# A change to a kernel

A Trainium2 kernel in raw Bass for eight cores. Each change is traced through the code before it is run; then its result is given, and at the end why.

## The inputs

From the reference program:

~~~python
D_MODEL = 1024
BATCH = 1
SEQ = 2048
DEPTH = 1
CHUNK = 64
N_MIXERS = 4
EXPAND = 2
D_INNER = EXPAND * D_MODEL
EPS = 1e-6
CONV_K = 31
FOX_HEAD_DIM = 128
FOX_HEADS = D_INNER // FOX_HEAD_DIM
QUERY_BLOCK = 128
GLA_HEADS = 4
GLA_KEY_DIM = D_INNER // 2
GLA_DK = GLA_KEY_DIM // GLA_HEADS
GLA_DV = D_INNER // GLA_HEADS
GLA_GATE_RANK = 16
GLA_GATE_NORM = 16.0
LRU_CONV_K = 4
LRU_BLOCKS = 16
LRU_BLOCK_W = D_INNER // LRU_BLOCKS
LRU_C = 8.0
kernel_name = "hybrid_interleaved_conv_fox_gla_rglru"
_drawn_inputs = setup_inputs
def setup_inputs(seed: int = 0) -> dict:
    key = jax.random.key(seed)
    ks = iter(jax.random.split(key, 40))
    f32 = jnp.float32
    def nrm(shape, scale):
        return jax.random.normal(next(ks), shape, f32) * scale
    def gain(shape):
        return 1.0 + nrm(shape, 0.01)
    n0, n1, n2, n3 = _count(0), _count(1), _count(2), _count(3)
    E, D = D_INNER, D_MODEL
    a0 = jax.random.uniform(next(ks), (n3, E), f32, 0.9, 0.999)
    s = a0 ** (1.0 / LRU_C)
    lam = jnp.log(s) - jnp.log1p(-s)
    return {
        "x": nrm((BATCH, SEQ, D), 1.0),
        "norm_g": gain((DEPTH, D)),
        "final_g": gain((D,)),
        "conv_w_in": nrm((n0, D, 3 * E), D ** -0.5),
        "conv_w_dw": nrm((n0, CONV_K, E), CONV_K ** -0.5),
        "conv_b_dw": nrm((n0, E), 0.02),
        "conv_ln_g": gain((n0, E)),
        "conv_ln_b": nrm((n0, E), 0.02),
        "conv_w_out": nrm((n0, E, D), E ** -0.5),
        "fox_w_in": nrm((n1, D, 4 * E + FOX_HEADS), D ** -0.5),
        "fox_b_f": 2.0 + nrm((n1, FOX_HEADS), 0.5),
        "fox_w_out": nrm((n1, E, D), E ** -0.5),
        "gla_w_in": nrm((n2, D, 2 * GLA_KEY_DIM + 2 * E), D ** -0.5),
        "gla_w_g1": nrm((n2, D, GLA_GATE_RANK), D ** -0.5),
        "gla_w_g2": nrm((n2, GLA_GATE_RANK, GLA_KEY_DIM), GLA_GATE_RANK ** -0.5),
        "gla_b_g": nrm((n2, GLA_KEY_DIM), 0.02),
        "gla_gn_g": gain((n2, GLA_DV)),
        "gla_w_out": nrm((n2, E, D), E ** -0.5),
        "lru_w_in": nrm((n3, D, 2 * E), D ** -0.5),
        "lru_w_conv": nrm((n3, LRU_CONV_K, E), LRU_CONV_K ** -0.5),
        "lru_b_conv": nrm((n3, E), 0.02),
        "lru_w_a": nrm((n3, LRU_BLOCKS, LRU_BLOCK_W, LRU_BLOCK_W), LRU_BLOCK_W ** -0.5),
        "lru_b_a": nrm((n3, E), 0.02),
        "lru_w_x": nrm((n3, LRU_BLOCKS, LRU_BLOCK_W, LRU_BLOCK_W), LRU_BLOCK_W ** -0.5),
        "lru_b_x": nrm((n3, E), 0.02),
        "lru_lam": lam,
        "lru_w_out": nrm((n3, E, D), E ** -0.5),
    }
def setup_inputs(seed=0):
    import zlib
    import numpy as np
    out = dict(_drawn_inputs(seed))
    spreads = {}
    factors = {'norm_g': 24.663,
     'final_g': 200.0,
     'conv_b_dw': 46.43,
     'conv_ln_g': 200.0,
     'conv_ln_b': 129.333}
    for name, (base, spread) in spreads.items():
        noise = np.random.default_rng([zlib.crc32(name.encode()), seed]).standard_normal(out[name].shape)
        drawn = base * np.exp(spread * noise) if base else spread * noise
        out[name] = __import__('jax').numpy.asarray(drawn.astype(out[name].dtype))
    for name, factor in factors.items():
        out[name] = (out[name] * factor).astype(out[name].dtype)
    return out
~~~

## The kernel

This version passes the check below. Parts that the changes do not touch are left out, as marked.

~~~python
from contextlib import ExitStack
import concourse.bass as bass
from concourse import mybir
CORES = 8
P = 128
SEQ = 2048
D = 1024
E = 2048
TAPS = 31
EPS = 1e-6
BLOCKS = E // P
PAIRS = BLOCKS // 2
KD = D // P
TOK = SEQ // CORES
TILES = TOK // P
PAD = 32
T = PAD + TOK
FIRST = PAD - (TAPS - 1)
X_PIECES = 4
KX = KD // X_PIECES
XC = 96
X_COLS = T // XC
BANK = 512
PART_A, PART_B, PART_G = 0, 1, 2
GATES_AFTER_PAIR = (0, 1, 1, 1, 1, 1, 1, 1)
ACT_TAPS = (14,) * 8
DVE_TAPS = tuple(TAPS - taps for taps in ACT_TAPS)
ADDS = tuple(taps // 2 for taps in ACT_TAPS)
ACT_STEP, DVE_STEP = 3.7, 3.7
LOOK = 6
HEAD_SPLITS = 3
RAW, SPLIT, PROD, PACC, SQ, UBANKS = 10, 5, 3, 6, 3, 4
BY_BLOCK = (0,)
LO_BY_DMA_FROM = 2
SPLIT_B = (3, 5, 7, 9, 11, 13, 15)
LATE = 3
RSTD_AT = 1, 1
OUT_FIRST = 3
SHIFT_PAIRS = 1
CENTER_PAIRS = 2
MERGE_AT = 8
TOTAL_PAIRS = 7
TOTALS_AT = (12, 16, 20)
SQUARES_AT = (1, 3, 5)
Y_GROUPS = [(0, 1), (1, 2)] + [(c, c + 2) for c in range(2, BLOCKS, 2)]
LAST_K = 4
Y_LO_1 = 10
WARM = 9, 5, 5, 4, 1
X_BC_K = 4
def chunk_order():
    order, gates = [(PART_G, 0)], iter(range(1, BLOCKS))
    for p in range(PAIRS):
        for blk in (2 * p, 2 * p + 1):
            order += [(PART_B, blk), (PART_A, blk)]
        order += [(PART_G, next(gates)) for _ in range(GATES_AFTER_PAIR[p])]
    return order + [(PART_G, blk) for blk in gates]
ORDER = chunk_order()
N_IN = len(ORDER)
N_ALL = N_IN + BLOCKS
AT = {chunk: i for i, chunk in enumerate(ORDER)}
def is_full(i):
    if i >= N_IN:
        return False
    kind, blk = ORDER[i]
    return kind == PART_G or kind == PART_B and blk not in SPLIT_B
FULL = [is_full(i) for i in range(N_ALL)]
RAW_GATES = 1 + sum(GATES_AFTER_PAIR[:PAIRS - 1])
def nth_split(i):
    return i - sum(FULL[:i])
SPLIT_CHUNKS = [i for i in range(N_ALL) if not FULL[i]]
def lo_on_dve(i):
    return i >= N_IN or ORDER[i][0] == PART_B or ORDER[i][1] < LO_BY_DMA_FROM
def nth_lo(i):
    return sum(lo_on_dve(j) == lo_on_dve(i) for j in SPLIT_CHUNKS if j < i)
def lo_slot_use(i):
    n = nth_split(i)
    return sum(not lo_on_dve(j) and (nth_split(j) - n) % SPLIT == 0 for j in SPLIT_CHUNKS if j < i) + 1
LAST_SPLIT_IN = max(i for i in SPLIT_CHUNKS if i < N_IN)
def out_after_y(g):
    return [k for k in (2 * g, 2 * g + 1) if OUT_FIRST <= k < BLOCKS]
TAP, MERGE, CENTER, TOTAL_C, TOTAL_S = "tap", "merge", "center", "total_c", "total_s"
def totals_at(p, n):
    steps = []
    if p == CENTER_PAIRS + 1 and n in TOTALS_AT:
        steps.append((TOTAL_C, TOTALS_AT.index(n)))
    if p > CENTER_PAIRS + 1 and p - 1 < TOTAL_PAIRS and n == TOTALS_AT[0]:
        steps.append((TOTAL_C, p - 1))
    if p == CENTER_PAIRS + 2 and n in SQUARES_AT:
        steps.append((TOTAL_S, SQUARES_AT.index(n)))
    if p > CENTER_PAIRS + 2 and p - 2 < TOTAL_PAIRS and n == SQUARES_AT[0]:
        steps.append((TOTAL_S, p - 2))
    return [(what, q, 0, side) for what, q in steps for side in range(2)]
def couples_of(p):
    if p in BY_BLOCK:
        return [(j, s) for s in range(2) for j in range(ADDS[p])]
    return [(j, s) for j in range(ADDS[p]) for s in range(2)]
def adds_of(p):
    if p in BY_BLOCK:
        return [(j, s) for s in range(2) for j in range(1, ADDS[p] + 1)]
    return [(j, 1) for j in range(1, ADDS[p] + 1)]
def add_side(p, s):
    return s if p in BY_BLOCK else 1
COUPLES = [(p, j, s) for p in range(PAIRS) for j, s in couples_of(p)]
COUPLE_AT = {couple: n for n, couple in enumerate(COUPLES)}
ADD_ORDER = [(p, j, s) for p in range(PAIRS) for j, s in adds_of(p)]
ADD_AT = {add: n for n, add in enumerate(ADD_ORDER)}
FILLS = [(p, j, s) for p, j, s in ADD_ORDER if j < ADDS[p]]
FILL_AT = {fill: n for n, fill in enumerate(FILLS)}
def conv_order():
    order = []
    for p in range(PAIRS):
        for n in range(2 * DVE_TAPS[p]):
            order.append((TAP, p, n // 2, n % 2))
            order += totals_at(p, n)
            if p and n == MERGE_AT:
                order += [(MERGE, p - 1, 0, side) for side in range(2)]
            if p == CENTER_PAIRS and n > MERGE_AT and (n - MERGE_AT) % 3 == 0 and (n - MERGE_AT) // 3 <= CENTER_PAIRS:
                order.append((CENTER, (n - MERGE_AT) // 3 - 1, 0, 0))
    return order + [(TOTAL_S, q, 0, side) for q in range(PAIRS - 2, TOTAL_PAIRS) for side in range(2)]
CONV = conv_order()
LAST_MERGES = [(MERGE, PAIRS - 1, 0, side) for side in range(2)]
TAPS_AND_MERGES = len(CONV)
CONV += LAST_MERGES
CONV_AT = {step: n for n, step in enumerate(CONV)}
def paced(count, budget, ready, fixed, cost):
    done, until, left = 0, [], 0.0
    for step in range(N_IN):
        left = min(left, 0.0) + budget - fixed(step)
        while done < count and left > 0 and ready(done) <= step:
            done, left = done + 1, left - cost
        until.append(done)
    return until
def split_next(step):
    return not FULL[step + LOOK] and lo_on_dve(step + LOOK)
def act_ready(n):
    p, _, s = COUPLES[n // 2]
    return AT[PART_A, 2 * p + add_side(p, s)] + (1 if p in (0, PAIRS - 1) else 2)
ACT_UNTIL = paced(2 * len(COUPLES), ACT_STEP, act_ready,
                  lambda i: 0.95 * (not FULL[i + LOOK]) * (1 if lo_on_dve(i + LOOK) else 2) + 0.28 * (ORDER[i][0] != PART_A), 0.41)
def adds_ready(products):
    done = 0
    while done < len(ADD_ORDER):
        p, j, side = ADD_ORDER[done]
        if 2 * COUPLE_AT[p, min(j, ADDS[p] - 1), side] + 2 > products:
            break
        done += 1
    return done
def dve_ready(n):
    what, p, _, _ = CONV[n]
    if what == MERGE:
        return next((i + 2 for i in range(N_IN) if ACT_UNTIL[i] >= 2 * COUPLE_AT[p, ADDS[p] - 1, 1] + 2), N_IN)
    return AT[PART_A, 2 * p + 1] + 1
DVE_UNTIL = paced(TAPS_AND_MERGES, DVE_STEP, dve_ready,
                  lambda i: 1.14 * split_next(i) + 0.37 * (ORDER[i][0] == PART_A), 0.40)
def step_of(n):
    return next((i for i in range(N_IN) if DVE_UNTIL[i] > n), N_IN)
def centered_at(p):
    return CONV_AT[(CENTER, p, 0, 0) if p < CENTER_PAIRS else (MERGE, p, 0, 1)]
SHIFT_STEP = step_of(CONV_AT[MERGE, SHIFT_PAIRS - 1, 0, 1]) + 1
SQUARE_STEP = [max(step_of(centered_at(p)) + 1, step_of(centered_at(0)) + 1 + p) for p in range(PAIRS)]
assert all(FULL[N_IN - LATE:N_IN]) and all(N_IN + k in SPLIT_CHUNKS for k in range(BLOCKS))
assert SHIFT_STEP + 2 <= step_of(CONV_AT[TAP, CENTER_PAIRS, 0, 0]) < N_IN
def conv_block_kernel(nc, xT, x_rows, ident_in, vec_in, w_dw, final_g, w_in, w_out, out):
    f32, f32r = mybir.dt.float32, mybir.dt.float32r
    ALU, ACT = mybir.AluOpType, mybir.ActivationFunctionType
    ctx = ExitStack()
    with ctx:
        base = 16512
        used = [base]
        def place(name, cols, dtype, at=None):
            if at is None:
                at = used[0]
                used[0] = at + 4 * cols
            return nc.alloc_sbuf_tensor_at(name, [P, cols], dtype, offset=at)
# ... lines 175 to 179 left out
        w_raw = place("w_raw", RAW * D, f32)
        w_hi = place("w_hi", SPLIT * D, f32r)
        w_lo = place("w_lo", SPLIT * D, f32r)
# ... lines 183 to 209 left out
        y_lo_2 = place("y_lo_2", (BLOCKS - Y_LO_1) * TOK, f32r, act_at)
        assert BLOCKS + Y_LO_1 <= 3 * KD * T // TOK and (BLOCKS - Y_LO_1) * TOK <= KD * T
        rows = place("rows", TILES * D, f32, v_at)
        fin_g = place("fin_g", D, f32, v_at + 4 * TILES * D)
        sq = place("sq", SQ * 2 * TOK, f32)
        var_bc = place("var_bc", TOK, f32)
        assert used[0] <= 229344, used[0]
# ... lines 217 to 220 left out
        u = [ctx.enter_context(nc.psum_tensor(f"u{n}", [P, BANK], f32)) for n in range(UBANKS)]
        acc = [ctx.enter_context(nc.psum_tensor(f"acc{n}", [P, BANK], f32)) for n in range(2)]
        bc_ps = ctx.enter_context(nc.psum_tensor("bc_ps", [P, BANK], f32))
        col_ps = ctx.enter_context(nc.psum_tensor("col_ps", [P, BANK], f32))
        shift, mean_bc, sq_bc = col_ps[:, 0:TOK], bc_ps[:, 0:TOK], bc_ps[:, TOK:2 * TOK]
        def part(t, n, size):
            return t[:, n * size:(n + 1) * size]
        def hk(t, k, lo=FIRST):
            return t[:, k * T + lo:(k + 1) * T]
        def stationary(t, i, k):
            at = (nth_split(i) % SPLIT) * D + k * P
            return t[:, at:at + P]
        def tap(c, k):
            return v[:, c * T + FIRST + k:c * T + FIRST + k + TOK]
        def weight(c, k):
            return wdw[:, c * TAPS + k:c * TAPS + k + 1]
        def blocks_in(t, g):
            lo, hi = Y_GROUPS[g]
            return t[:, lo * TOK:hi * TOK]
        def y_lo(lo, hi):
            if hi <= Y_LO_1:
                return y_lo_1[:, lo * TOK:hi * TOK]
            return y_lo_2[:, (lo - Y_LO_1) * TOK:(hi - Y_LO_1) * TOK]
        def blocks_of(t):
            return t.rearrange("p (c t) -> p c t", t=TOK)
        def over(ps, n):
            return ps.unsqueeze(1).broadcast_to([P, n, TOK])
        def sem(name):
            return ctx.enter_context(nc.semaphore(name))
        vec_in_sem, ident_loaded, wdw_in, fin_in = sem("vec_in"), sem("ident_in"), sem("wdw_in"), sem("fin_in")
        x_in = [sem(f"x_in{n}") for n in range(X_PIECES)]
        w_in_sem = [sem(f"w_in{n}") for n in range(RAW)]
        rows_in, rows_out = [sem(f"rows_in{n}") for n in range(TILES)], sem("rows_out")
        const_set, x_squared, x_added, x_folded = sem("const_set"), sem("x_squared"), sem("x_added"), sem("x_folded")
        x_col = sem("x_col")
        x_eps_set, x_rstd, x_diag, x_bc = sem("x_eps_set"), sem("x_rstd"), sem("x_diag"), sem("x_bc")
        x_gained, h_set, h_hi_set, h_lo_set = sem("x_gained"), sem("h_set"), sem("h_hi_set"), sem("h_lo_set")
        hi_set, neg_set, lo_set, mm_done = sem("hi_set"), sem("neg_set"), sem("lo_set"), sem("mm_done")
        lo_added = [sem(f"lo_added{n}") for n in range(SPLIT)]
        sig_ready, v_ready, gate_ready, raw_silu = sem("sig_ready"), sem("v_ready"), sem("gate_ready"), sem("raw_silu")
        first_gate = sem("first_gate")
        prod_ready, pool_added, tap_done = sem("prod_ready"), sem("pool_added"), sem("tap_done")
        conv_done, shift_bc, shift_set, centered = sem("conv_done"), sem("shift_bc"), sem("shift_set"), sem("centered")
        squared, sums_done, mean_sq = sem("squared"), sem("sums_done"), sem("mean_sq")
        total_c_set, total_s_set = sem("total_c_set"), sem("total_s_set")
        var_set, var_col = sem("var_set"), sem("var_col")
        v_eps_set, v_rstd, v_diag, v_bc = sem("v_eps_set"), sem("v_rstd"), sem("v_diag"), sem("v_bc")
        mean_off, scaled, swished, gated = sem("mean_off"), sem("scaled"), sem("swished"), sem("gated")
        y_hi_set, y_lo_set, out_done = sem("y_hi_set"), sem("y_lo_set"), sem("out_done")
        fin_scaled, summed, row_sq = sem("fin_scaled"), sem("summed"), sem("row_sq")
        row_eps_set, row_rstd, row_done = sem("row_eps_set"), sem("row_rstd"), sem("row_done")
        def wait_loaded(eng, i):
            eng.wait_ge(w_in_sem[i % RAW], 16 * (i // RAW + 1))
        def wait_lo(eng, i):
            if lo_on_dve(i):
                eng.wait_ge(lo_set, nth_lo(i) + 1)
            else:
                eng.wait_ge(lo_added[nth_split(i) % SPLIT], 16 * lo_slot_use(i))
        def wait_used(eng, i):
            eng.wait_ge(mm_done, i + 1)
        def wait_drained(eng, i):
            kind, blk = ORDER[i]
            eng.wait_ge({PART_A: v_ready, PART_B: sig_ready, PART_G: gate_ready}[kind], blk + 1)
        def free_split_slot(eng, i):
            n = nth_split(i)
            if n >= SPLIT:
                wait_used(eng, SPLIT_CHUNKS[n - SPLIT])
        def adds_through(p, j, side):
            return ADD_AT[p, j, side] + 1
        def taps_through(p, j, side):
            return 2 * sum(DVE_TAPS[:p]) + 2 * j + side + 1
        def wait_centered(eng, p):
            if p < CENTER_PAIRS:
                eng.wait_ge(centered, p + 1)
            else:
                eng.wait_ge(conv_done, 2 * p + 2)
        def source(i):
            if i < N_IN:
                kind, blk = ORDER[i]
                return w_in[kind * BLOCKS + blk]
            return w_out[i - N_IN]
        def wait_raw_free(eng, i):
            if FULL[i]:
                wait_used(eng, i)
            elif lo_on_dve(i):
                eng.wait_ge(lo_set, nth_lo(i) + 1)
            else:
                eng.wait_ge(neg_set, nth_lo(i) + 1)
        block = ctx.enter_context(nc.Block())
        @block.sync
        def _(sp):
            def load_w(i):
                if i >= RAW:
                    wait_raw_free(sp, i - RAW)
                sp.dma_start(part(w_raw, i % RAW, D), source(i)).then_inc(w_in_sem[i % RAW], 16)
            sp.dma_start(vec[:, :], vec_in).then_inc(vec_in_sem, 16)
            for n in range(X_PIECES):
                sp.dma_start(part(x_sb, n, KX * T), xT[n]).then_inc(x_in[n], 16)
            load_w(0)
            sp.dma_start(ident[:, :], ident_in).then_inc(ident_loaded, 16)
            load_w(1)
            sp.dma_start(wdw[:, :], w_dw).then_inc(wdw_in, 16)
            for i in range(2, N_ALL - LAST_K):
                load_w(i)
            sp.wait_ge(conv_done, BLOCKS)
            sp.dma_start(fin_g[:, :], final_g.partition_broadcast(P)).then_inc(fin_in, 16)
            for t in range(TILES):
                sp.dma_start(part(rows, t, D), x_rows[t * P:(t + 1) * P, :]).then_inc(rows_in[t], 16)
            for i in range(N_ALL - LAST_K, N_ALL):
                load_w(i)
            for t in range(TILES):
                for b in range(2):
                    sp.wait_ge(row_done, 2 * t + b + 1)
                    sp.dma_start(out[t * P:(t + 1) * P, b * BANK:(b + 1) * BANK],
                                 part(rows, 2 * t + b, BANK)).then_inc(rows_out, 16)
            sp.wait_ge(rows_out, 2 * TILES * 16)
        @block.scalar
        def _(act):
            def make_hi(i):
                if FULL[i]:
                    return
                wait_loaded(act, i)
                free_split_slot(act, i)
                nc.scalar.activation(part(w_hi, nth_split(i) % SPLIT, D), part(w_raw, i % RAW, D), ACT.Copy)\
                  .then_inc(hi_set, 1)
                if not lo_on_dve(i):
                    nc.scalar.activation(part(w_lo, nth_split(i) % SPLIT, D), part(w_raw, i % RAW, D), ACT.Copy,
                                         scale=-1.0).then_inc(neg_set, 1)
            def drain(i):
                kind, blk = ORDER[i]
                if kind == PART_A:
                    return
                act.wait_ge(mm_done, i + 1)
                if kind == PART_B:
                    if blk >= 2:
                        act.wait_ge(v_ready, blk - 1)
                    nc.scalar.activation(part(sig, blk % 2, T)[:, FIRST:T], u[i % UBANKS][:, FIRST:T], ACT.Sigmoid)\
                      .then_inc(sig_ready, 1)
                else:
                    nc.scalar.activation(part(gate, blk, TOK), u[i % UBANKS][:, 0:TOK],
                                         ACT.Copy if blk < RAW_GATES else ACT.Silu).then_inc(gate_ready, 1)
            def products(lo, hi):
                for r in range(lo, hi):
# ... lines 364 to 366 left out
                    if k == 0:
                        act.wait_ge(v_ready, c + 1)
                        if c >= PACC:
                            act.wait_ge(conv_done, c - PACC + 1)
                    if j == 0:
                        dst = part(pacc, c % PACC, 2 * TOK)
                    else:
                        fill = FILL_AT[p, j, add_side(p, s)]
                        if side == 0 and fill >= PROD and (p in BY_BLOCK or s == 0):
                            act.wait_ge(pool_added, adds_through(*FILLS[fill - PROD]))
                        dst = part(prod, 2 * (fill % PROD) + s, 2 * TOK)
                    dst = dst[:, side * TOK:(side + 1) * TOK]
# ... lines 379 to 381 left out
                    else:
                        nc.scalar.activation(dst, tap(c, k), ACT.Copy, scale=weight(c, k)).then_inc(prod_ready, 1)
            def square(p):
                wait_centered(act, p)
                if p >= SQ:
                    act.wait_ge(total_s_set, 2 * (p - SQ + 1))
                nc.scalar.activation(part(sq, p % SQ, 2 * TOK), part(conv, p, 2 * TOK), ACT.Square).then_inc(squared, 1)
            for n in range(X_PIECES):
                act.wait_ge(x_in[n], 16)
                nc.scalar.activation(part(x_sq, n, KX * T), part(x_sb, n, KX * T), ACT.Square).then_inc(x_squared, 1)
            for i in range(HEAD_SPLITS):
                make_hi(i)
            for n in range(X_PIECES):
                act.wait_ge(h_set, n + 1)
                nc.scalar.activation(part(h_hi, n, KX * T), part(h, n, KX * T), ACT.Copy).then_inc(h_hi_set, 1)
            for i in range(HEAD_SPLITS, LOOK):
                make_hi(i)
            act.wait_ge(wdw_in, 16)
            for i in range(N_IN - LATE):
                if i:
# ... lines 402 to 405 left out
                if i == SHIFT_STEP + 1:
                    act.wait_ge(shift_bc, 1)
                    nc.scalar.activation(shift, bc_ps[:, 0:TOK], ACT.Copy).then_inc(shift_set, 1)
                for p in range(PAIRS):
                    if SQUARE_STEP[p] == i:
# ... lines 411 to 416 left out
            make_hi(N_IN + 1)
            act.wait_ge(sums_done, 1)
            nc.scalar.activation(msq[:, :], bc_ps[:, 0:TOK], ACT.Square).then_inc(mean_sq, 1)
            act.wait_ge(gate_ready, RAW_GATES)
            act.wait_ge(first_gate, 1)
            nc.scalar.activation(gate[:, 0:RAW_GATES * TOK], gate[:, 0:RAW_GATES * TOK], ACT.Silu).then_inc(raw_silu, 1)
            act.wait_ge(var_col, TILES)
            act.wait_ge(v_rstd, 1)
            for t in range(TILES):
                nc.scalar.activation(diag[:, t * P:(t + 1) * P], ident[:, :], ACT.Copy, scale=v_r[:, t:t + 1])\
# ... lines 427 to 429 left out
            def swish(g):
                act.wait_ge(scaled, g + 1)
                for c in range(*Y_GROUPS[g]):
                    nc.scalar.activation(part(conv, c, TOK), part(conv, c, TOK), ACT.Silu,
                                         scale=lng[:, c:c + 1], bias=lnb[:, c:c + 1]).then_inc(swished, 1)
            def split_y(g):
                act.wait_ge(gated, g + 1)
                if g == 0:
                    wait_used(act, LAST_SPLIT_IN)
                nc.scalar.activation(blocks_in(y_hi, g), blocks_in(conv, g), ACT.Copy).then_inc(y_hi_set, 1)
            swish(0)
            for g in range(len(Y_GROUPS)):
# ... lines 442 to 448 left out
            for t in range(TILES):
                for b in range(2):
                    act.wait_ge(summed, 2 * t + b + 1)
                    nc.scalar.activation(u[2 * t + b][:, :], part(rows, 2 * t + b, BANK), ACT.Square,
                                         accum_out=row_ss[:, 2 * t + b:2 * t + b + 1]).then_inc(row_sq, 1)
        @block.vector
        def _(dve):
            def make_lo(i):
                if FULL[i] or not lo_on_dve(i):
                    return
                dve.wait_ge(hi_set, nth_split(i) + 1)
                slot = nth_split(i) % SPLIT
                nc.vector.tensor_tensor(part(w_lo, slot, D), part(w_raw, i % RAW, D),
                                        part(w_hi, slot, D).bitcast(f32), ALU.subtract).then_inc(lo_set, 1)
            def glu(i):
                kind, blk = ORDER[i]
                if kind != PART_A:
                    return
                dve.wait_ge(mm_done, i + 1)
                dve.wait_ge(sig_ready, blk + 1)
                nc.vector.tensor_tensor(part(v, blk, T)[:, FIRST:T], u[i % UBANKS][:, FIRST:T],
                                        part(sig, blk % 2, T)[:, FIRST:T], ALU.mult).then_inc(v_ready, 1)
            def conv_steps(lo, hi):
                for what, p, j, side in CONV[lo:hi]:
                    c = 2 * p + side
                    if what == TAP:
                        conv_tap(p, j, side, c)
                    elif what == MERGE:
                        dve.wait_ge(pool_added, adds_through(p, ADDS[p], add_side(p, side)))
                        dve.wait_ge(tap_done, taps_through(p, DVE_TAPS[p] - 1, side))
                        nc.vector.tensor_tensor(part(conv, c, TOK), dve_sum(p, side),
                                                part(pacc, c % PACC, 2 * TOK)[:, 0:TOK], ALU.add).then_inc(conv_done, 1)
                    elif what == TOTAL_C:
                        wait_centered(dve, p)
                        add_total(mean_bc, all_c, part(conv, c, TOK), c, total_c_set)
                    elif what == TOTAL_S:
                        dve.wait_ge(squared, p + 1)
                        add_total(sq_bc, all_s, part(sq, 2 * (p % SQ) + side, TOK), c, total_s_set)
                    else:
                        dve.wait_ge(shift_set, 1)
                        dve.wait_ge(conv_done, 2 * p + 2)
                        piece = blocks_of(part(conv, p, 2 * TOK))
                        nc.vector.tensor_tensor(piece, piece, over(shift, 2), ALU.subtract).then_inc(centered, 1)
            def add_total(total, all_of, piece, c, done):
                if c == 0:
                    nc.vector.tensor_scalar(total, piece, 1.0, None, op0=ALU.mult).then_inc(done, 1)
                    return
                dve.wait_ge(done, c)
                nc.vector.tensor_tensor(total if c < 2 * TOTAL_PAIRS - 1 else all_of[:, :], total, piece, ALU.add)\
                  .then_inc(done, 1)
            def dve_sum(p, side):
                return part(acc[side], p % 2, TOK)
            def conv_tap(p, j, side, c):
# ... lines 502 to 510 left out
                elif j == 0:
                    dve.wait_ge(shift_set, 1)
                    nc.vector.scalar_tensor_tensor(out=a, in0=tap(c, k), scalar=weight(c, k), in1=shift,
                                                   op0=ALU.mult, op1=ALU.subtract).then_inc(tap_done, 1)
                else:
                    nc.vector.scalar_tensor_tensor(out=a, in0=tap(c, k),
# ... lines 517 to 550 left out
            for n in range(X_PIECES):
                dve.wait_ge(h_hi_set, n + 1)
                nc.vector.tensor_tensor(part(h_lo, n, KX * T), part(h, n, KX * T),
                                        part(h_hi, n, KX * T).bitcast(f32), ALU.subtract).then_inc(h_lo_set, 1)
            for i in range(HEAD_SPLITS, LOOK):
                make_lo(i)
# ... lines 557 to 571 left out
            dve.wait_ge(mean_sq, 1)
            nc.vector.tensor_tensor(var_bc[:, :], sq_bc, msq[:, :], ALU.subtract).then_inc(var_set, 1)
            dve.wait_ge(var_set, 1)
            for t in range(TILES):
# ... lines 576 to 578 left out
            dve.wait_ge(var_col, TILES)
            nc.vector.tensor_scalar(v_eps, v_var, EPS, None, op0=ALU.add).then_inc(v_eps_set, 1)
            def take_mean_off(g):
                piece, n = blocks_of(blocks_in(conv, g)), Y_GROUPS[g][1] - Y_GROUPS[g][0]
                nc.vector.tensor_tensor(piece, piece, over(bc_ps[:, 0:TOK], n), ALU.subtract).then_inc(mean_off, 1)
            def scale(g):
                piece, n = blocks_of(blocks_in(conv, g)), Y_GROUPS[g][1] - Y_GROUPS[g][0]
                dve.wait_ge(mean_off, g + 1)
                nc.vector.tensor_tensor(piece, piece, over(col_ps[:, 0:TOK], n), ALU.mult).then_inc(scaled, 1)
            def apply_gate(g):
                hi = Y_GROUPS[g][1]
                dve.wait_ge(swished, hi)
                dve.wait_ge(raw_silu, 1)
                dve.wait_ge(gate_ready, max(hi, RAW_GATES))
                nc.vector.tensor_tensor(blocks_in(conv, g), blocks_in(conv, g), blocks_in(gate, g), ALU.mult)\
                  .then_inc(gated, 1)
            def split_y(g):
                dve.wait_ge(y_hi_set, g + 1)
                lo, hi = Y_GROUPS[g]
                if lo >= Y_LO_1:
                    wait_used(dve, N_IN - 1)
                nc.vector.tensor_tensor(y_lo(lo, hi), blocks_in(conv, g), blocks_in(y_hi, g).bitcast(f32),
                                        ALU.subtract).then_inc(y_lo_set, 1)
            for g in range(4):
                take_mean_off(g)
# ... lines 604 to 618 left out
            for t in range(TILES):
                dve.wait_ge(rows_in[t], 16)
                for b in range(2):
                    dve.wait_ge(out_done, 2 * t + b + 1)
                    nc.vector.tensor_tensor(part(rows, 2 * t + b, BANK), u[2 * t + b][:, :], part(rows, 2 * t + b, BANK),
                                            ALU.add).then_inc(summed, 1)
                dve.wait_ge(row_sq, 2 * t + 2)
                nc.vector.tensor_scalar(row_eps[:, t:t + 1], row_ss[:, 2 * t:2 * t + 1], row_ss[:, 2 * t + 1:2 * t + 2],
                                        float(D) * EPS, op0=ALU.add, op1=ALU.add).then_inc(row_eps_set, 1)
                dve.wait_ge(row_rstd, t + 1)
                dve.wait_ge(fin_scaled, 1)
# ... lines 630 to 635 left out
        def _(pool):
            pool.wait_ge(vec_in_sem, 16)
            for k in range(KD):
                if k % KX == 0:
                    pool.wait_ge(x_in[k // KX], 16)
                nc.gpsimd.tensor_scalar(part(xg, k, T), part(x_sb, k, T), nrm[:, k:k + 1], 1.0,
                                        op0=ALU.mult, op1=ALU.mult).then_inc(x_gained, 1)
            pool.wait_ge(const_set, 1)
            pool.wait_ge(x_eps_set, 1)
            nc.gpsimd.tensor_tensor(x_r, x_eps, half4[0:XC, 0:X_COLS], ALU.pow).then_inc(x_rstd, 1)
            def add_lo(i):
                if FULL[i] or lo_on_dve(i):
                    return
                pool.wait_ge(neg_set, nth_lo(i) + 1)
                slot = nth_split(i) % SPLIT
                pool.dma_start(part(w_lo, slot, D), source(i), accum_op=ALU.add).then_inc(lo_added[slot], 16)
            def add_products(lo, hi):
                for n in range(lo, hi):
                    p, j, side = ADD_ORDER[n]
                    first = side if p in BY_BLOCK else 0
                    at = ((2 * p + first) % PACC) * 2 * TOK
                    total = pacc[:, at:at + (side - first + 1) * 2 * TOK]
                    if j < ADDS[p]:
                        pool.wait_ge(prod_ready, 2 * COUPLE_AT[p, j, side] + 2)
                        if j > 1:
                            pool.wait_ge(pool_added, adds_through(p, j - 1, side))
                        at = (2 * (FILL_AT[p, j, side] % PROD) + first) * 2 * TOK
                        nc.gpsimd.tensor_tensor(total, total, prod[:, at:at + (side - first + 1) * 2 * TOK], ALU.add)\
                          .then_inc(pool_added, 1)
                    else:
                        pool.wait_ge(pool_added, adds_through(p, ADDS[p] - 1, side))
                        halves = total.rearrange("p (s h t) -> p s h t", h=2, t=TOK)
                        nc.gpsimd.tensor_tensor(halves[:, :, 0, :], halves[:, :, 0, :], halves[:, :, 1, :], ALU.add)\
                          .then_inc(pool_added, 1)
            for i in range(N_IN):
                if i + LOOK < N_IN:
                    add_lo(i + LOOK)
                add_products(adds_ready(ACT_UNTIL[i - 1]) if i else 0, adds_ready(ACT_UNTIL[i]))
            add_products(adds_ready(ACT_UNTIL[N_IN - 1]), len(ADD_ORDER))
            pool.wait_ge(v_eps_set, 1)
            nc.gpsimd.tensor_tensor(v_r, v_eps, half4[:, 0:TILES], ALU.pow).then_inc(v_rstd, 1)
            for t in range(TILES):
                pool.wait_ge(row_eps_set, t + 1)
                nc.gpsimd.tensor_tensor(row_r[:, t:t + 1], row_eps[:, t:t + 1], half4[:, 0:1], ALU.pow).then_inc(row_rstd, 1)
        @block.tensor
        def _(pe):
            pe.wait_ge(const_set, 4)
            def warm_up():
                for n in range(X_PIECES + 1):
                    if n:
                        pe.wait_ge(x_in[n - 1], 16)
                    for _ in range(WARM[n]):
                        nc.tensor.matmul(u[UBANKS - 1][:, 0:P], ones_e[:, :], ones_e[:, :], start=True, stop=True)
            warm_up()
            for half in range(2):
                pe.wait_ge(x_folded, half + 1)
                for n in range(X_COLS):
                    at = half * T + n * XC
                    last = nc.tensor.matmul(col_ps[0:XC, n:n + 1], x_sum[:, at:at + XC], ones[:, 0:1],
                                            start=half == 0 and n == 0, stop=half == 1, skip_group_check=True)
            last.then_inc(x_col, 1)
            def spread_x_rstd():
                pe.wait_ge(x_diag, X_COLS)
                for n in range(X_COLS):
                    last = nc.tensor.matmul(bc_ps[:, n * XC:(n + 1) * XC], ones[0:XC, :], diag[0:XC, n * XC:(n + 1) * XC],
                                            start=True, stop=True)
                last.then_inc(x_bc, 1)
            def spread_rstd():
                pe.wait_ge(v_diag, TILES)
                for t in range(TILES):
                    last = nc.tensor.matmul(col_ps[:, t * P:(t + 1) * P], ones[:, :], diag[:, t * P:(t + 1) * P],
                                            start=True, stop=True)
                last.then_inc(v_bc, 1)
            def project(i):
                lo = PAD if ORDER[i][0] == PART_G else FIRST
                to = u[i % UBANKS][:, 0:TOK] if lo == PAD else u[i % UBANKS][:, FIRST:T]
                if i >= UBANKS:
                    wait_drained(pe, i - UBANKS)
                if FULL[i]:
                    wait_loaded(pe, i)
                    for k in range(KD):
                        if i == 0:
                            if k == X_BC_K:
                                spread_x_rstd()
                            pe.wait_ge(x_gained, k + 1)
                        if i == 1 and k % KX == 0:
                            pe.wait_ge(h_set, k // KX + 1)
                        if (i - (N_IN - LATE), k) == RSTD_AT:
                            spread_rstd()
                        at = (i % RAW) * D + k * P
                        last = nc.tensor.matmul(to, w_raw[:, at:at + P], hk(h if i else xg, k, lo),
                                                start=k == 0, stop=k == KD - 1)
                else:
                    wait_lo(pe, i)
                    for k in range(KD):
                        if i == SPLIT_CHUNKS[0] and k % KX == 0:
                            pe.wait_ge(h_lo_set, k // KX + 1)
                        for n, (w, hp) in enumerate(((w_hi, h_hi), (w_hi, h_lo), (w_lo, h_hi))):
                            last = nc.tensor.matmul(to, stationary(w, i, k), hk(hp, k, lo),
                                                    start=k == 0 and n == 0, stop=k == KD - 1 and n == 2)
                last.then_inc(mm_done, 1)
            def sum_for_shift():
                for c in range(2 * SHIFT_PAIRS):
                    pe.wait_ge(conv_done, c + 1)
                    last = nc.tensor.matmul(bc_ps[:, 0:TOK], ones_s[:, :], part(conv, c, TOK),
                                            start=c == 0, stop=c == 2 * SHIFT_PAIRS - 1)
                last.then_inc(shift_bc, 1)
            def add_totals():
                pe.wait_ge(total_c_set, 2 * TOTAL_PAIRS)
                pe.wait_ge(total_s_set, 2 * TOTAL_PAIRS)
                nc.tensor.matmul(mean_bc, ones_e[:, :], all_c[:, :], start=True, stop=False, skip_group_check=True)
                nc.tensor.matmul(sq_bc, ones_e[:, :], all_s[:, :], start=False, stop=False, skip_group_check=True)
            def add_sums(p):
                wait_centered(pe, p)
                for side in range(2):
                    nc.tensor.matmul(mean_bc, ones_e[:, :], part(conv, 2 * p + side, TOK), start=False,
                                     stop=p == PAIRS - 1 and side == 1, skip_group_check=True)
                pe.wait_ge(squared, p + 1)
                for side in range(2):
                    last = nc.tensor.matmul(sq_bc, ones_e[:, :], part(sq, 2 * (p % SQ) + side, TOK), start=False,
                                            stop=p == PAIRS - 1 and side == 1, skip_group_check=True)
                if p == PAIRS - 1:
                    last.then_inc(sums_done, 1)
# ... lines 759 to 767 left out
            def wait_y(k):
                pe.wait_ge(y_lo_set, next(g for g, (lo, hi) in enumerate(Y_GROUPS) if k < hi) + 1)
            def out_step(k, t, b, last_k):
                i = N_IN + k
                y_parts = part(y_hi, k, TOK), y_lo(k, k + 1)
                for n, (y, w) in enumerate(((0, w_hi), (1, w_hi), (0, w_lo))):
                    at = (nth_split(i) % SPLIT) * D + b * BANK
                    last = nc.tensor.matmul(u[2 * t + b][:, :], y_parts[y][:, t * P:(t + 1) * P],
                                            w[:, at:at + BANK], start=k == 0 and n == 0, stop=last_k and n == 2)
                return last
            for k in range(BLOCKS - LAST_K):
                wait_lo(pe, N_IN + k)
                wait_y(k)
                for t in range(TILES):
                    for b in range(2):
                        if k == 0:
                            wait_drained(pe, N_IN - UBANKS + 2 * t + b)
                        last = out_step(k, t, b, False)
                last.then_inc(mm_done, 1)
# ... lines 787 to 794 left out
def kernel(**inputs):
# ... lines 796 to 799 left out
    def arr(name):
        return np.asarray(inputs[name])
    def by_partition(a):
        return np.ascontiguousarray(a.reshape(-1, P).T)
# ... lines 804 to 827 left out
    args = [nc.dram_tensor(f"{n}_dram", in_maps[0][n].shape, mb.dt.from_np(in_maps[0][n].dtype),
                           kind="ExternalInput").ap() for n in names]
    out = nc.dram_tensor("out_dram", (TOK, D), mb.dt.float32, kind="ExternalOutput").ap()
# ... lines 831 to 834 left out
~~~

## The check

Each version is built for the chip and then run in the instruction-level simulator with its race detector on. The run must end, and the outputs must be finite and agree with the reference within bounds. A version can fail by a data race, a semaphore race, a deadlock, NaN or inf, wrong values, a read of memory that it has not written, or a refusal by the build. The simulator fills memory that was never written with NaN and refuses most reads of bytes that still belong to an earlier tile. The race detector takes semaphore waits and drains, with what follows from them, as order. Queue order serves between TensorE's matmuls and transposes, except in the row-tile case below; on another engine it does not order a compute instruction's write after an earlier compute instruction's read, whatever the distance. It also counts as data races, when nothing orders them, two engines on one PSUM bank and 32-partition quadrant, reads included; two matmuls from different row tiles of one tiling mode into one bank and quadrant; and two Pool instructions in which different Q7 cores both read or both write the same 16 partitions, the cores being counted from each operand's start partition. A wait on an engine's compute instruction covers its earlier compute instructions. Most reads of SBUF or PSUM bytes last written under another tensor's name are refused, padding included.

## Change 1, to the kernel above

~~~diff
--- before.py
+++ after.py
@@ -29,10 +29,11 @@
 ACT_STEP, DVE_STEP = 3.7, 3.7
 LOOK = 6
 HEAD_SPLITS = 3
-RAW, SPLIT, PROD, PACC, SQ, UBANKS = 10, 5, 3, 6, 3, 4
+RAW, SPLIT, PROD, PACC, SQ, UBANKS = 6, 7, 3, 6, 3, 4
 BY_BLOCK = (0,)
-LO_BY_DMA_FROM = 2
-SPLIT_B = (3, 5, 7, 9, 11, 13, 15)
+FULL_W, LO_BY_DVE, LO_BY_NEG, HI_BY_CAST = "full", "lo_by_dve", "lo_by_neg", "hi_by_cast"
+LOOK_CAST = 8
+DMA_SEMS = 8
 LATE = 3
 RSTD_AT = 1, 1
 OUT_FIRST = 3
@@ -58,23 +59,38 @@
 N_IN = len(ORDER)
 N_ALL = N_IN + BLOCKS
 AT = {chunk: i for i, chunk in enumerate(ORDER)}
-def is_full(i):
+def way_of(i):
     if i >= N_IN:
-        return False
+        return LO_BY_DVE
     kind, blk = ORDER[i]
-    return kind == PART_G or kind == PART_B and blk not in SPLIT_B
-FULL = [is_full(i) for i in range(N_ALL)]
+    if kind == PART_G:
+        return FULL_W
+    if kind == PART_A:
+        return LO_BY_DVE if blk < 2 else HI_BY_CAST
+    if blk < 2:
+        return FULL_W
+    return LO_BY_DVE if blk % 2 else HI_BY_CAST
+WAY = [way_of(i) for i in range(N_ALL)]
+FULL = [way == FULL_W for way in WAY]
 RAW_GATES = 1 + sum(GATES_AFTER_PAIR[:PAIRS - 1])
+def nth(ways, i):
+    return sum(way in ways for way in WAY[:i])
 def nth_split(i):
-    return i - sum(FULL[:i])
+    return nth((LO_BY_DVE, LO_BY_NEG, HI_BY_CAST), i)
+def nth_raw(i):
+    return nth((FULL_W, LO_BY_DVE, LO_BY_NEG), i)
+def nth_hi(i):
+    return nth((LO_BY_DVE, LO_BY_NEG), i)
+def nth_dve_lo(i):
+    return nth((LO_BY_DVE,), i)
+def nth_neg(i):
+    return nth((LO_BY_NEG, HI_BY_CAST), i)
+def nth_cast(i):
+    return nth((HI_BY_CAST,), i)
 SPLIT_CHUNKS = [i for i in range(N_ALL) if not FULL[i]]
+RAW_CHUNKS = [i for i in range(N_ALL) if WAY[i] != HI_BY_CAST]
 def lo_on_dve(i):
-    return i >= N_IN or ORDER[i][0] == PART_B or ORDER[i][1] < LO_BY_DMA_FROM
-def nth_lo(i):
-    return sum(lo_on_dve(j) == lo_on_dve(i) for j in SPLIT_CHUNKS if j < i)
-def lo_slot_use(i):
-    n = nth_split(i)
-    return sum(not lo_on_dve(j) and (nth_split(j) - n) % SPLIT == 0 for j in SPLIT_CHUNKS if j < i) + 1
+    return WAY[i] == LO_BY_DVE
 LAST_SPLIT_IN = max(i for i in SPLIT_CHUNKS if i < N_IN)
 def out_after_y(g):
     return [k for k in (2 * g, 2 * g + 1) if OUT_FIRST <= k < BLOCKS]
@@ -136,7 +152,7 @@
     p, _, s = COUPLES[n // 2]
     return AT[PART_A, 2 * p + add_side(p, s)] + (1 if p in (0, PAIRS - 1) else 2)
 ACT_UNTIL = paced(2 * len(COUPLES), ACT_STEP, act_ready,
-                  lambda i: 0.95 * (not FULL[i + LOOK]) * (1 if lo_on_dve(i + LOOK) else 2) + 0.28 * (ORDER[i][0] != PART_A), 0.41)
+                  lambda i: 0.95 * {FULL_W: 0, LO_BY_NEG: 2}.get(WAY[i + LOOK], 1) + 0.28 * (ORDER[i][0] != PART_A), 0.41)
 def adds_ready(products):
     done = 0
     while done < len(ADD_ORDER):
@@ -230,6 +246,10 @@
         def stationary(t, i, k):
             at = (nth_split(i) % SPLIT) * D + k * P
             return t[:, at:at + P]
+        def split_slot(t, i):
+            return part(t, nth_split(i) % SPLIT, D)
+        def raw_slot(i):
+            return part(w_raw, nth_raw(i) % RAW, D)
         def tap(c, k):
             return v[:, c * T + FIRST + k:c * T + FIRST + k + TOK]
         def weight(c, k):
@@ -256,7 +276,8 @@
         x_eps_set, x_rstd, x_diag, x_bc = sem("x_eps_set"), sem("x_rstd"), sem("x_diag"), sem("x_bc")
         x_gained, h_set, h_hi_set, h_lo_set = sem("x_gained"), sem("h_set"), sem("h_hi_set"), sem("h_lo_set")
         hi_set, neg_set, lo_set, mm_done = sem("hi_set"), sem("neg_set"), sem("lo_set"), sem("mm_done")
-        lo_added = [sem(f"lo_added{n}") for n in range(SPLIT)]
+        lo_added = [sem(f"lo_added{n}") for n in range(DMA_SEMS)]
+        hi_cast = [sem(f"hi_cast{n}") for n in range(DMA_SEMS)]
         sig_ready, v_ready, gate_ready, raw_silu = sem("sig_ready"), sem("v_ready"), sem("gate_ready"), sem("raw_silu")
         first_gate = sem("first_gate")
         prod_ready, pool_added, tap_done = sem("prod_ready"), sem("pool_added"), sem("tap_done")
@@ -270,12 +291,13 @@
         fin_scaled, summed, row_sq = sem("fin_scaled"), sem("summed"), sem("row_sq")
         row_eps_set, row_rstd, row_done = sem("row_eps_set"), sem("row_rstd"), sem("row_done")
         def wait_loaded(eng, i):
-            eng.wait_ge(w_in_sem[i % RAW], 16 * (i // RAW + 1))
+            n = nth_raw(i)
+            eng.wait_ge(w_in_sem[n % RAW], 16 * (n // RAW + 1))
         def wait_lo(eng, i):
             if lo_on_dve(i):
-                eng.wait_ge(lo_set, nth_lo(i) + 1)
+                eng.wait_ge(lo_set, nth_dve_lo(i) + 1)
             else:
-                eng.wait_ge(lo_added[nth_split(i) % SPLIT], 16 * lo_slot_use(i))
+                eng.wait_ge(lo_added[nth_neg(i) % DMA_SEMS], 16 * (nth_neg(i) // DMA_SEMS + 1))
         def wait_used(eng, i):
             eng.wait_ge(mm_done, i + 1)
         def wait_drained(eng, i):
@@ -300,19 +322,22 @@
                 return w_in[kind * BLOCKS + blk]
             return w_out[i - N_IN]
         def wait_raw_free(eng, i):
-            if FULL[i]:
+            if WAY[i] == FULL_W:
                 wait_used(eng, i)
-            elif lo_on_dve(i):
-                eng.wait_ge(lo_set, nth_lo(i) + 1)
+            elif WAY[i] == LO_BY_DVE:
+                eng.wait_ge(lo_set, nth_dve_lo(i) + 1)
             else:
-                eng.wait_ge(neg_set, nth_lo(i) + 1)
+                eng.wait_ge(neg_set, nth_neg(i) + 1)
         block = ctx.enter_context(nc.Block())
         @block.sync
         def _(sp):
             def load_w(i):
-                if i >= RAW:
-                    wait_raw_free(sp, i - RAW)
-                sp.dma_start(part(w_raw, i % RAW, D), source(i)).then_inc(w_in_sem[i % RAW], 16)
+                if WAY[i] == HI_BY_CAST:
+                    return
+                n = nth_raw(i)
+                if n >= RAW:
+                    wait_raw_free(sp, RAW_CHUNKS[n - RAW])
+                sp.dma_start(raw_slot(i), source(i)).then_inc(w_in_sem[n % RAW], 16)
             sp.dma_start(vec[:, :], vec_in).then_inc(vec_in_sem, 16)
             for n in range(X_PIECES):
                 sp.dma_start(part(x_sb, n, KX * T), xT[n]).then_inc(x_in[n], 16)
@@ -339,13 +364,16 @@
             def make_hi(i):
                 if FULL[i]:
                     return
+                if WAY[i] == HI_BY_CAST:
+                    act.wait_ge(hi_cast[nth_cast(i) % DMA_SEMS], 16 * (nth_cast(i) // DMA_SEMS + 1))
+                    nc.scalar.activation(split_slot(w_lo, i), split_slot(w_hi, i).bitcast(f32), ACT.Copy, scale=-1.0)\
+                      .then_inc(neg_set, 1)
+                    return
                 wait_loaded(act, i)
                 free_split_slot(act, i)
-                nc.scalar.activation(part(w_hi, nth_split(i) % SPLIT, D), part(w_raw, i % RAW, D), ACT.Copy)\
-                  .then_inc(hi_set, 1)
-                if not lo_on_dve(i):
-                    nc.scalar.activation(part(w_lo, nth_split(i) % SPLIT, D), part(w_raw, i % RAW, D), ACT.Copy,
-                                         scale=-1.0).then_inc(neg_set, 1)
+                nc.scalar.activation(split_slot(w_hi, i), raw_slot(i), ACT.Copy).then_inc(hi_set, 1)
+                if WAY[i] == LO_BY_NEG:
+                    nc.scalar.activation(split_slot(w_lo, i), raw_slot(i), ACT.Copy, scale=-1.0).then_inc(neg_set, 1)
             def drain(i):
                 kind, blk = ORDER[i]
                 if kind == PART_A:
@@ -456,10 +484,9 @@
             def make_lo(i):
                 if FULL[i] or not lo_on_dve(i):
                     return
-                dve.wait_ge(hi_set, nth_split(i) + 1)
-                slot = nth_split(i) % SPLIT
-                nc.vector.tensor_tensor(part(w_lo, slot, D), part(w_raw, i % RAW, D),
-                                        part(w_hi, slot, D).bitcast(f32), ALU.subtract).then_inc(lo_set, 1)
+                dve.wait_ge(hi_set, nth_hi(i) + 1)
+                nc.vector.tensor_tensor(split_slot(w_lo, i), raw_slot(i), split_slot(w_hi, i).bitcast(f32),
+                                        ALU.subtract).then_inc(lo_set, 1)
             def glu(i):
                 kind, blk = ORDER[i]
                 if kind != PART_A:
@@ -643,12 +670,17 @@
             pool.wait_ge(const_set, 1)
             pool.wait_ge(x_eps_set, 1)
             nc.gpsimd.tensor_tensor(x_r, x_eps, half4[0:XC, 0:X_COLS], ALU.pow).then_inc(x_rstd, 1)
+            def cast_hi(i):
+                if WAY[i] != HI_BY_CAST:
+                    return
+                free_split_slot(pool, i)
+                pool.dma_start(split_slot(w_hi, i), source(i)).then_inc(hi_cast[nth_cast(i) % DMA_SEMS], 16)
             def add_lo(i):
                 if FULL[i] or lo_on_dve(i):
                     return
-                pool.wait_ge(neg_set, nth_lo(i) + 1)
-                slot = nth_split(i) % SPLIT
-                pool.dma_start(part(w_lo, slot, D), source(i), accum_op=ALU.add).then_inc(lo_added[slot], 16)
+                pool.wait_ge(neg_set, nth_neg(i) + 1)
+                pool.dma_start(split_slot(w_lo, i), source(i), accum_op=ALU.add)\
+                    .then_inc(lo_added[nth_neg(i) % DMA_SEMS], 16)
             def add_products(lo, hi):
                 for n in range(lo, hi):
                     p, j, side = ADD_ORDER[n]
@@ -667,7 +699,11 @@
                         halves = total.rearrange("p (s h t) -> p s h t", h=2, t=TOK)
                         nc.gpsimd.tensor_tensor(halves[:, :, 0, :], halves[:, :, 0, :], halves[:, :, 1, :], ALU.add)\
                           .then_inc(pool_added, 1)
+            for i in range(LOOK_CAST):
+                cast_hi(i)
             for i in range(N_IN):
+                if i + LOOK_CAST < N_IN:
+                    cast_hi(i + LOOK_CAST)
                 if i + LOOK < N_IN:
                     add_lo(i + LOOK)
                 add_products(adds_ready(ACT_UNTIL[i - 1]) if i else 0, adds_ready(ACT_UNTIL[i]))
@@ -722,7 +758,7 @@
                             pe.wait_ge(h_set, k // KX + 1)
                         if (i - (N_IN - LATE), k) == RSTD_AT:
                             spread_rstd()
-                        at = (i % RAW) * D + k * P
+                        at = (nth_raw(i) % RAW) * D + k * P
                         last = nc.tensor.matmul(to, w_raw[:, at:at + P], hk(h if i else xg, k, lo),
                                                 start=k == 0, stop=k == KD - 1)
                 else:
~~~

### Trace

1. The diff, hunk by hunk.
 - Constants: `RAW` 10→6, `SPLIT` 5→7, new `LOOK_CAST = 8` and `DMA_SEMS = 8`. `w_raw`, `w_hi` and `w_lo` change size.
 - `way_of`, `WAY` and the `nth_*` counters replace `is_full` and `nth_lo`. Some B chunks that were full become `HI_BY_CAST`.
 - `ACT_UNTIL` gets new step costs.
 - `split_slot` and `raw_slot` helpers are added.
 - Semaphores: `lo_added` has 8, `hi_cast` has 8, `w_in_sem` has 6.
 - `wait_loaded`, `wait_lo`, `wait_raw_free` and `load_w` use the new counters; cast chunks skip `load_w`.
 - `make_hi`: a cast chunk waits on `hi_cast` and writes -hi into `w_lo`.
 - `make_lo` waits `hi_set` by `nth_hi`.
 - Pool: `cast_hi` is new, `add_lo` is re-indexed, and a prologue `for i in range(LOOK_CAST): cast_hi(i)` is added.
 - PE: a full chunk reads its `w_raw` slot by `nth_raw`.

2. Space. Before: 10 + 5 + 5 = 20 units of `D` columns. After: 6 + 7 + 7 = 20. The total placed is unchanged, so `assert used[0] <= 229344` sees the same sum. Seven more semaphores are named (22 in these three lists against 15); the Trainium skill gives 256 per core, and the printed names stay well below that.

3. The order by hand. `ORDER` is: 0 G0, 1 B0, 2 A0, 3 B1, 4 A1, 5 B2, 6 A2, 7 B3, 8 A3, 9 G1, 10 B4, 11 A4, 12 B5, 13 A5, 14 G2, 15 B6, 16 A6, 17 B7, 18 A7, and so on to 47 (G15). `N_IN` is 48.
 - `WAY`: 0, 1, 3 full; 2, 4 `LO_BY_DVE`; 5, 6 `HI_BY_CAST`; 7 `LO_BY_DVE`; 8 cast; 9 full; 10, 11 cast; 12 DVE; 13 cast; 14 full; 15, 16 cast; 17 DVE; 18 cast.
 - Chunk 5 was full before (block 2 is not in the old `SPLIT_B`). It now needs a cast and a low part.
 - The tail assert on full chunks 45 to 47 holds, and each out chunk is `LO_BY_DVE`. `WAY[i + LOOK]` reaches index 53 of 64.

4. Raw slots. `RAW_CHUNKS` starts 0, 1, 2, 3, 4, 7, 9, 12, 14. Chunk 9 has n = 6, goes to slot 0 and waits `wait_raw_free(sp, 0)`, `mm_done >= 1`. Chunk 12 (n = 7) waits for chunk 1, `mm_done >= 2`; chunk 14 (n = 8) waits for chunk 2, `lo_set >= 1`. PE reads slot `nth_raw(i) % RAW`, the slot that `raw_slot` loaded. Reader and loader agree, with `w_in_sem[n % RAW]` reaching 16 * (n // 6 + 1).

5. Is the cast DMA legal? `w_hi` is f32r and `source(i)` is f32. The Trainium skill's DMA page says that a cast needs the GpSimd path and that a float32r destination always casts; `pool.dma_start` is that path. `make_hi` reads `w_hi` by `bitcast(f32)` under its own name after `hi_cast` reaches its full 16. Legal, and ordered.

6. `make_hi` for a cast chunk no longer calls `free_split_slot` on ACT. Can it overwrite a `w_lo` slot still being read? `cast_hi` made Pool wait for the slot's previous user through `mm_done`, and the ACT wait on that DMA's semaphore follows it. For chunk 11 (n = 7, slot 0), Pool waits for `SPLIT_CHUNKS[0]` = 2, `mm_done >= 3`. The order carries over to ACT.

7. `hi_set` is now incremented only for chunks 2, 4, 7, 12, ..., and `make_lo` waits `nth_hi(i) + 1` = 1, 2, 3, 4. The counts match.

8. Low parts of the cast chunks. `wait_lo(pe, i)` waits `lo_added[nth_neg(i) % 8] >= 16 * (nth_neg(i) // 8 + 1)`. For chunk 5, `nth_neg` is 0, so PE waits `lo_added[0] >= 16`. Which instruction gives that increment? Only `add_lo`, with `.then_inc(lo_added[nth_neg(i) % DMA_SEMS], 16)`.
 - The Pool calls are `for i in range(LOOK_CAST): cast_hi(i)`, which casts 5 and 6, then the loop over i with `cast_hi(i + LOOK_CAST)` and `add_lo(i + LOOK)`.
 - Trip i = 0 calls `cast_hi(8)` and `add_lo(6)`. Trip 1 calls `cast_hi(9)`, which returns, and `add_lo(7)`, which returns. Trip 2: `cast_hi(10)`, `add_lo(8)`. The last trip that adds is i = 41, `add_lo(47)`.
 - Hence `add_lo` is called for 6 to 47 only. There is no prologue for 0 to 5. Under the old rules those chunks were full or had their low part on DVE, so nothing was missing. Chunk 5 is now a cast chunk, and its `add_lo(5)` is never issued. The Pool block from its `def _(pool)` to `@block.tensor` is printed without gaps.

9. Is chunk 5's negation at least issued? ACT's `for i in range(HEAD_SPLITS, LOOK): make_hi(i)` covers 3, 4, 5. Chunk 5 waits `hi_cast[0] >= 16`, writes -hi to slot 2 of `w_lo` and raises `neg_set` to 1. The next step, adding the source, is the missing one.

10. Could another increment of `lo_added[0]` let PE through, giving a wrong value instead of a stop? The next chunk with `nth_neg % 8 == 0` is the ninth cast chunk. The casts are 5, 6, 8, 10, 11, 13, 15, 16, 18, so it is chunk 18, at Pool trip 12. Before that, trip 5 calls `cast_hi(13)`. Chunk 13 has `nth_split` 9 (2, 4, 5, 6, 7, 8, 10, 11, 12 precede it), so `free_split_slot` waits for `SPLIT_CHUNKS[2]` = 5, `mm_done >= 6`. `mm_done` reaches 6 only when `project(5)` ends, and `project(5)` waits on `lo_added[0]`. Pool therefore stops at trip 5 at the latest, before `add_lo(18)`.

11. Does anything else raise `mm_done`? Only PE does, after each input chunk, in order. PE completes 0 to 4 (`mm_done` 5) and waits in `wait_lo(pe, 5)`. That is a closed cycle: PE needs `lo_added[0]`, Pool needs `mm_done >= 6`. ACT's drain of chunk 5 and SP's later loads stop behind it too.

12. Could something fail sooner? Up to chunk 4, splits 2 and 4 use slots 0 and 1, casts 5, 6, 8 use slots 2, 3, 5, and 10 uses slot 6, all first uses. Full chunks 0, 1 and 3 use raw slots 0, 1 and 3. `adds_ready` pacing changes only through `ACT_UNTIL`; the body of `products` is partly left out, but its printed waits stay tied to the same counts. No earlier race appears in the printed lines.

13. Weighing. The one fault found is certain on every schedule: no instruction can satisfy the wait for chunk 5's low part, and the only later increment of that semaphore lies behind that same wait. The forecast is that the run stalls with PE at chunk 5 and Pool at the cast for chunk 13, a deadlock met before any output is stored.

Verdict before the run: it deadlocks (chance of passing: 3 in 100).

### Result

The version deadlocked.

~~~text
DeadlockException: Deadlock detected!
simulate(): machine quiescent with 46 timeline(s) still parked — deadlock:
  core 0 I-112: parked on SemWait { wait: SyncWait { sync_type: semaphore, id: 133, ant_name: Some("mm_done"), wait_mode: sem_ge_imm, wait_value: Some(10), wait_reg: None }, receive_overhead_ns: 0 }
  core 0 I-1793: parked on SemWait { wait: SyncWait { sync_type: semaphore, id: 133, ant_name: Some("mm_done"), wait_mode: sem_ge_imm, wait_value: Some(6), wait_reg: None }, receive_overhead_ns: 8 }
  core 0 I-2155: parked on SemWait { wait: SyncWait { sync_type: semaphore, id: 134, ant_name: Some("lo_added0"), wait_mode: sem_ge_imm, wait_value: Some(16), wait_reg: None }, receive_overhead_ns: 29 }
~~~

## Trying a fix

Step 8 found it: `add_lo(5)` is never issued. The message agrees: PE parks at `lo_added0` for 16, Pool at `mm_done` 6 for chunk 13's cast, SP at `mm_done` 10. A prologue for chunks 0 to 5 must follow the first casts.

~~~diff
--- before.py
+++ after.py
@@ -702,4 +702,6 @@
             for i in range(LOOK_CAST):
                 cast_hi(i)
+            for i in range(LOOK):
+                add_lo(i)
             for i in range(N_IN):
                 if i + LOOK_CAST < N_IN:
~~~

Only chunk 5 acts in the new loop. Its wait for `neg_set` 1 follows the casts and `x_rstd`, so ACT can reach its negation without later Pool work. Each later cast waits seven splits back, for a chunk whose low part is already issued, and eight semaphores outlast seven slots. The space is unchanged. What remains is the rounding of the cast and the left-out ACT and DVE tails with six raw slots, a moderate risk. Chance of passing: 82 in 100.

The patched version passed the check.

The run confirms that the added calls end the stall and that nothing behind it fails the check; the patched version was not run on a chip. The patch cures the fault and keeps the change whole. It gives up one overlap: the cast of chunk 8 is now issued only after chunk 5's negation. "Each later cast waits seven splits back" is false: chunks 8 and 10 take first-use slots and wait for none.

## Why change 1 failed

The rule comes from the code: `add_lo` is the only instruction that raises `lo_added`, and PE waits for it on every split chunk whose low part is not made on DVE.

Before the change, chunks 0 to 5 were full or had `lo_on_dve` true, so a loop starting at `LOOK` left nothing out.

A chip would hang too: the Trainium skill's page on debugging hangs names unsatisfiable semaphore waits as a cause.

The trace in hindsight. The forecast was right. Steps 8 and 10 decided it: the missing call, and the fact that no later increment could release PE.

Step 13 is false in "the only later increment of that semaphore". There are 21 cast chunks, so `nth_neg` 8 and 16, chunks 18 and 31, both raise `lo_added[0]`. Both calls lie behind Pool's stop, so the finding stands. Step 8 is also loose in "The last trip that adds is i = 41": `add_lo(47)` is called there but returns, since chunk 47 is full, and the last chunk with an add is 38, at trip 32. The called range 6 to 47 is right.

The trace names no second fault, and the run of the patched version shows none: it leaves the cast, slot reuse and raw-slot indexing of steps 4 to 7 without objection from the checker. Step 12 rests in part on the left-out lines of `products`.

To carry over. When a change moves work units to another path inside a look-ahead pipeline, check for each stage of that path that its prologue covers the first units. Here the loop starting at `LOOK` had no prologue, because no unit below `LOOK` had needed that stage.
